# A change to a kernel

A Trainium2 kernel in raw Bass. Each change is traced through the code before it is run; then its result is given, and at the end why.

## The inputs

From the reference program:

~~~python
D_MODEL = 1024
BATCH = 1
SEQ = 256
DEPTH = 2
D_FF = 2816
EPS = 1e-6
FOURIER_GROUPS = 8
FOURIER_GROUP_DIM = 128
FOURIER_WIDTH = FOURIER_GROUPS * FOURIER_GROUP_DIM
DIL_PAIRS = ((128, 1), (512, 4), (2048, 16))
DIL_HEADS_PER_GROUP = 2
DIL_HEAD_DIM = 64
DIL_HEADS = DIL_HEADS_PER_GROUP * len(DIL_PAIRS)
DIL_WIDTH = DIL_HEADS * DIL_HEAD_DIM
DIL_OUT_WIDTH = DIL_HEADS_PER_GROUP * DIL_HEAD_DIM
DIFF_HEADS = 4
DIFF_HEAD_DIM = 64
DIFF_QK_WIDTH = DIFF_HEADS * 2 * DIFF_HEAD_DIM
DIFF_V_DIM = 2 * DIFF_HEAD_DIM
DIFF_V_WIDTH = DIFF_HEADS * DIFF_V_DIM
SUBLN_EPS = 1e-5
Q_BLOCK = 128
IN_WIDTH = FOURIER_WIDTH + 3 * DIL_WIDTH + 2 * DIFF_QK_WIDTH + DIFF_V_WIDTH
N_BRANCHES = 3
NUM_BUCKETS = 32
MAX_DISTANCE = 1024
N_BIAS_HEADS = DIL_HEADS + DIFF_HEADS
NEG_INF = -1e30
DEPTH_2 = 1
MOBA_HEADS = 8
MOBA_HEAD_DIM = 128
MOBA_WIDTH = MOBA_HEADS * MOBA_HEAD_DIM
MOBA_BLOCK = 256
MOBA_TOPK = 3
MOBA_QCHUNK = 32
ROPE_DIM = MOBA_HEAD_DIM // 4
ROPE_THETA = 500000.0
def setup_inputs(seed=0):
    out = dict(first_inputs(seed))
    for name, value in second_inputs(seed + 1).items():
        if name != "x":
            out[name + "_2"] = value
    return out
def setup_inputs(seed=0):
    import zlib
    import numpy as np
    out = dict(_drawn_inputs(seed))
    spreads = {}
    factors = {}
    for name, (base, spread) in spreads.items():
        noise = np.random.default_rng([zlib.crc32(name.encode()), seed]).standard_normal(out[name].shape)
        drawn = base * np.exp(spread * noise) if base else spread * noise
        out[name] = jnp.asarray(drawn.astype(out[name].dtype))
    for name, factor in factors.items():
        out[name] = (out[name] * factor).astype(out[name].dtype)
    return out
~~~

## The kernel

This version passes the check below. Parts that the changes do not touch are left out, as marked.

~~~python
import math
from contextlib import ExitStack
import concourse.bass as bass
from concourse import mybir
import numpy as np
F32 = mybir.dt.float32
U32 = mybir.dt.uint32
I32 = mybir.dt.int32
F32R = mybir.dt.float32r
ALU = mybir.AluOpType
ACT = mybir.ActivationFunctionType
AX = mybir.AxisListType
P = 128
# ... lines 14 to 16 left out
DC = D // P
LAYERS = 2
D_FF = 2816
FF_TILES = D_FF // P
UNIT = DC * P
TILE_UNITS = 3
TILE = TILE_UNITS * UNIT
RING = 4
BUFS = 4
# ... lines 26 to 28 left out
DIL_GROUPS, DIL_SLOTS, DH = 3, 2, 64
DIFF_HEADS = 4
BIAS_HEADS = DIL_GROUPS * DIL_SLOTS + DIFF_HEADS
# ... lines 32 to 34 left out
DIL_UNITS = DIL_SLOTS * TT
# ... lines 36 to 38 left out
VEC = 2 * TOK
# ... lines 40 to 45 left out
ADA = 6 * DC
# ... lines 47 to 52 left out
CAP = 64
PASSES = TOK // CAP
LAYER_STEPS, MOE_STEPS = 50, 2 * PAIRS + 1
# ... lines 56 to 75 stand in the diff
LP = 56
# ... lines 77 to 87 left out
AT_BIAS, AT_RING, AT_UNITS, AT_HS, AT_REST = 4384, 9504, 21792, 29984, 34080
SBUF_BASE, SBUF_FLOATS = 16512, 53208
def build(nc, stream, experts, x_in, konst_in, cpad_in, layer_in, lam_in, cols_in, relb_in, onehot_in, konst1_in,
          konst2_in, bias_rows, out):
    with ExitStack() as ctx:
        def sb(name, at, shape, dt=F32):
            assert at + math.prod(shape[1:]) <= SBUF_FLOATS, name
            return nc.alloc_sbuf_tensor_at(name, shape, dt, offset=SBUF_BASE + 4 * at)
        def rest(name, at, *shape, dt=F32):
            return sb(name, AT_REST + at, [P, *shape], dt)
# ... lines 98 to 101 left out
        mod = sb("mod", AT_MOD, [P, ADA])
# ... lines 103 to 112 left out
        ring = sb("ring", AT_RING, [P, RING, TILE])
        u_hi = [sb(f"u_hi{i}", AT_UNITS + 2 * i * UNIT, [P, UNIT], F32R) for i in range(BUFS)]
        u_lo = [sb(f"u_lo{i}", AT_UNITS + (2 * i + 1) * UNIT, [P, UNIT], F32R) for i in range(BUFS)]
# ... lines 116 to 136 left out
        S = [rest(f"S{i}", 11520 + 768 * i, 768) for i in range(3)]
        C_MAX, C_SUM, C_REC = (8, 10, 28), (12, 14, 30), (24, 26, 59)
        PT = rest("PT", 13824, 2, 768)
# ... lines 140 to 146 stand in the diff
        fraw = rest("fraw", 11520, 2, 2, TOK)
# ... lines 148 to 223 left out
        ps = ctx.enter_context(nc.psum_tensor("ps", [P, 8, 512], F32))
# ... lines 225 to 233 left out
        before = konst2[:, K2_BEFORE:K2_BEFORE + P]
# ... lines 235 to 246 left out
        FSUM = 7
# ... lines 248 to 250 left out
        tile_landed = [sem(f"tile_landed{i}") for i in range(RING)]
        unit_started, unit_hi, unit_lo = sem("unit_started"), sem("unit_hi"), sem("unit_lo")
        ada_used, ada_row, ada_cols, ada_taken = sem("ada_used"), sem("ada_row"), sem("ada_cols"), sem("ada_taken")
# ... lines 254 to 257 left out
        cpad_ready = sem("cpad_ready")
# ... lines 259 to 263 left out
        sq_ready, ssum_ready, std_ready = sem("sq_ready"), sem("ssum_ready"), sem("std_ready")
# ... lines 265 to 269 left out
        qk_taken, gates_scaled = sem("qk_taken"), sem("gates_scaled")
# ... lines 271 to 320 left out
        def unit_count(l, k, g=0):
            return l * LU + g * 12 + (k + 1)
# ... lines 323 to 333 stand in the diff
        IN_PART, OUT_PART = slice(0, 2 * DC * P), slice(2 * DC * P, TILE)
# ... lines 335 to 340 left out
        def in_rows(e, i):
            ring_slot, x = tile_place(e, i)
            return ring_slot[:, IN_PART] if x is None else extra_in[x][:, :]
# ... lines 344 to 355 left out
        def _(sp):
# ... lines 357 to 361 left out
            sp.dma_start(ring[:, 0, :], stream[0]).then_inc(tile_landed[0], 16)
            for s in range(1, RING):
                sp.dma_start(ring[:, s, :], stream[s]).then_inc(tile_landed[s], 16)
# ... lines 365 to 390 stand in the diff
                    extra_columns(1)
            def first_expert_tile(j):
                part = IN_PART if j < 4 else slice(0, TILE)
                sp.dma_start(slot(j)[:, part], experts[j][:, part]).then_inc(moe_landed[j], 16)
            wait_free(LAYERS, ST - RING)
            first_expert_tile(0)
            sp.wait_ge(gates_ready, LAYERS * DC + DC)
            first_expert_tile(4)
            sp.wait_ge(ys_ready, LAYERS * DC + DC)
            extra_rows(0)
            extra_columns(0)
            for j in range(1, RING):
                wait_free(LAYERS, ST - RING + j)
                first_expert_tile(j)
            sp.wait_ge(out_ready, LAYERS * OUTS + OUTS)
# ... lines 406 to 449 left out
        def _(pool):
            pool.dma_start(cols[:, :], cols_in).then_inc(konst1_landed, 16)
            pool.wait_ge(tile_landed[0], 16)
# ... lines 453 to 463 left out
            pool.wait_ge(scores_made, LAYERS * UNITS)
# ... lines 465 to 471 left out
            pool.wait_ge(out_ready, LAYERS * OUTS + OUTS)
# ... lines 473 to 475 left out
            diagonals(mod[:, 5 * DC:6 * DC])
# ... lines 477 to 481 left out
        def _(a):
# ... lines 483 to 489 stand in the diff
            def next_unit(l, k):
# ... lines 491 to 501 stand in the diff
                    nc.scalar.activation(sq[:, 2 * b:2 * b + 2, :], x[:, 2 * b:2 * b + 2, :], ACT.Square).then_inc(sq_ready, 1)
            def round_x(q, gain):
                for b in range(OUTS):
                    a.wait_ge(x_ready, q * OUTS + (b + 1))
                    for c in (2 * b, 2 * b + 1):
                        op = nc.scalar.activation(hs[:, c, 0, :], x[:, c, :], ACT.Copy, scale=lp_all[:, q // 3, gain + c:gain + c + 1])
                    op.then_inc(h_hi, 1)
                    nc.scalar.activation(sq[:, 2 * b:2 * b + 2, :], x[:, 2 * b:2 * b + 2, :], ACT.Square).then_inc(sq_ready, 1)
            def root(q, eps, bank=SSUM):
                a.wait_ge(ssum_ready, q + 1)
                nc.scalar.activation(std[:, 0:TOK], ps[:, bank, 0:TOK], ACT.Sqrt, bias=eps_col[eps],
                                     scale=1.0 / D).then_inc(std_ready, 1)
            def ffn(l, f):
                k0 = (FFN1, FFN2)[f]
                def move_gate(i, g=0):
                    a.wait_ge(gate_ready, f_count(l, f, i, g))
                    nc.scalar.activation(gu[:, (i - 1) % 4, 0, :], ps[:, 2 * (i % 2), TOK:2 * TOK], ACT.Copy).then_inc(gate_moved, 1)
                def move_up(i, g=0):
                    a.wait_ge(up_ready, f_count(l, f, i, g))
                    nc.scalar.activation(gu[:, (i - 1) % 4, 1, :], ps[:, 2 * (i % 2) + 1, TOK:2 * TOK], ACT.Copy).then_inc(up_moved, 1)
# ... lines 522 to 546 left out
                if l == 0 and f == 0:
                    a.wait_ge(cpad_landed, 16)
                    nc.scalar.activation(cpad[:, :, :], cpad[:, :, :], ACT.Silu).then_inc(cpad_ready, 1)
# ... lines 550 to 566 left out
            def first_unit(k):
                a.wait_ge(tile_landed[0], 16)
                nc.scalar.activation(u_hi[k][:, :], ring[:, 0, k * UNIT:(k + 1) * UNIT], ACT.Copy).then_inc(unit_hi, 1)
            def take_vec(g):
                a.wait_ge(vec_ready, g + 1)
                nc.scalar.activation(vecs[0:BIAS_HEADS, g, :], ps[0:BIAS_HEADS, VEC_BANKS[g], :], ACT.Copy).then_inc(vec_taken, 1)
# ... lines 573 to 584 left out
            for l in range(LAYERS):
                ffn(l, 0)
                round_x(l * 3 + 1, LP_MIX)
                def take_proj(r):
# ... lines 589 to 591 left out
                    if r < 2:
                        nc.scalar.activation(vc[:, t, :], ps[:, 4 + t, :], ACT.Copy, scale=f).then_inc(proj_taken, 1)
                    elif r < 4:
                        nc.scalar.activation(vb[:, t, :], ps[:, 6 + t, 0:384], ACT.Copy, scale=f)
                        nc.scalar.activation(a_tok[:, t, 0:P], ps[:, 6 + t, 384:512], ACT.Copy, scale=f).then_inc(proj_taken, 1)
                    else:
                        n = 512 - half * P
                        nc.scalar.activation(a_tok[:, t, P + half * 512:P + half * 512 + n], ps[:, 2 * half + t, 0:n],
                                             ACT.Copy, scale=f).then_inc(proj_taken, 1)
# ... lines 601 to 614 left out
                def take_pt(u):
                    a.wait_ge(pt_ready, l * UNITS + u + 1)
                    n = 768 if u < DIL_UNITS else 256
                    nc.scalar.activation(PT[:, u % 2, 0:n], ps[:, 4:6, :].rearrange("p a b -> p (a b)")[:, 0:n],
                                         ACT.Copy).then_inc(pt_taken, 1)
# ... lines 620 to 634 left out
                for u in range(UNITS + 1):
# ... lines 636 to 640 left out
                    if w == DIL_UNITS - 1:
                        a.wait_ge(ob_ready, l + 1)
                        nc.scalar.activation(obs[:, 0, :], ps[:, 6, 0:TOK], ACT.Copy).then_inc(ob_hi, 1)
                    if w >= DIL_UNITS and w % 2 == 1:
                        hh = (w - DIL_UNITS) // 2
                        a.wait_ge(oc_ready, l * DIFF_HEADS + hh + 1)
                        nc.scalar.activation(oc[:, hh, :], ps[:, 7 - hh % 2, 0:TOK], ACT.Copy).then_inc(oc_taken, 1)
# ... lines 648 to 738 left out
            for u in range(HEADS + 3):
# ... lines 740 to 742 left out
                if 2 <= u < HEADS + 2:
                    a.wait_ge(pt_ready, U0 + u - 1)
                    nc.scalar.activation(mPT[:, u % 2, :], ps[:, 4, 0:384], ACT.Copy).then_inc(pt_taken, 1)
                if u >= 3:
                    a.wait_ge(oa_ready, u - 2)
                    nc.scalar.activation(oas[:, u - 3, 0, :], ps[:, 6 + (u - 3) % 2, 0:TOK], ACT.Copy).then_inc(oa_hi, 1)
# ... lines 749 to 751 left out
                if u == HEADS - 1:
                    a.wait_ge(proj_ready, L * PROJ + 17)
                    nc.scalar.activation(glow[0:RANK, :], ps[0:RANK, 5, 0:TOK], ACT.Copy).then_inc(proj_taken, 1)
# ... lines 755 to 786 left out
            def round_merged2(m):
                a.wait_ge(merged_made, L * DC + m + 1)
                nc.scalar.activation(ms2[:, m, 0, :], mraw2[:, m % 2, :], ACT.Copy).then_inc(merged_hi, 1)
# ... lines 790 to 803 left out
            for i in range(GLA_HEADS):
                a.wait_ge(go_made, i + 1)
                nc.scalar.activation(gos[:, 2 * i:2 * i + 2, 0, :], go[:, 2 * i:2 * i + 2, :], ACT.Copy).then_inc(go_hi, 1)
# ... lines 807 to 811 left out
            for m in range(2, DC):
                k0 = SG0 + 4 * m
# ... lines 814 to 824 left out
            nc.scalar.activation(rlog[:, :], ps[:, 0, 0:TOK], ACT.Copy).then_inc(route_taken, 1)
            a.wait_ge(ssum_ready, Q + 3)
            nc.scalar.activation(std_tok, ps[:, 6, 0:TT], ACT.Sqrt, bias=eps_col[EPS2], scale=1.0 / D).then_inc(std_ready, 1)
            def take_htok(i):
                half, t = divmod(i, TT)
                a.wait_ge(htok_ready, i + 1)
                nc.scalar.activation(h_tok[:, t, half * 512:half * 512 + 512], ps[:, 2 + i, :], ACT.Copy, scale=rtok2[:, t:t + 1]).then_inc(htok_taken, 1)
# ... lines 832 to 842 left out
            nc.scalar.activation(total[:, :], ps[:, 1, 0:EXPERTS], ACT.Copy).then_inc(route_taken, 1)
            a.wait_ge(route_ready, 3)
            nc.scalar.activation(wtT[:, :], ps[:, 1, 0:TOK], ACT.Copy).then_inc(route_taken, 1)
            a.wait_ge(rows_ready, 2)
            for i, bank in enumerate((0, 7)):
                nc.scalar.activation(gate_rows[:, i * 512:(i + 1) * 512], ps[:, bank, :], ACT.Copy).then_inc(rows_taken, 1)
            for i, bank in enumerate((0, 7)):
                part = slice(i * CAP, (i + 1) * CAP)
                nc.scalar.activation(gate_half[part, :], ps[part, bank, :], ACT.Copy).then_inc(rows_taken, 1)
            a.wait_ge(flags_ready, 1)
            again = a.value_load(flags[0:1, 1:2], min_val=0, max_val=1)
            def take_places(n, b):
                a.wait_ge(placeT_ready, n + 1)
                nc.scalar.activation(placeT[:, b, :], ps[:, 5, 0:TOK], ACT.Copy).then_inc(placeT_taken, 1)
            def take_hidden(n, j):
                a.wait_ge(hid_ready, n * PAIRS + (j + 1))
                nc.scalar.activation(hid_tok[:, j % 2, :], ps[:, j % 2, 0:2 * P], ACT.Copy).then_inc(htok_copied, 1)
# ... lines 860 to 888 left out
            for i in range(2):
                nc.scalar.activation(norm_rows[:, i * 512:(i + 1) * 512], ps[:, (2, 5)[i], :], ACT.Copy).then_inc(rows_taken, 1)
# ... lines 891 to 900 left out
        @block.vector
# ... lines 902 to 913 stand in the diff
                v.wait_ge(rstd_ready, q + 1)
# ... lines 915 to 924 left out
            def low_x(q, gain, b):
                v.wait_ge(h_hi, q * OUTS + (b + 1))
                for c in (2 * b, 2 * b + 1):
                    op = nc.vector.scalar_tensor_tensor(out=hs[:, c, 1, :], in0=x[:, c, :], scalar=lp_all[:, q // 3, gain + c:gain + c + 1],
                                                        in1=hs[:, c, 0, :].bitcast(F32), op0=ALU.mult, op1=ALU.subtract)
                op.then_inc(h_ready, 1)
            def update(add, q, gain):
                for b in range(OUTS):
                    add(b).then_inc(x_ready, 1)
                    if gain is not None and b > 0:
# ... lines 935 to 942 stand in the diff
                                                        in1=cols[:, w:w + DC], op0=ALU.add, op1=ALU.mult))
                step(nc.vector.tensor_tensor(both_gain[:, :], modgain[:, 0:DC], cols[:, C_GFIN:C_GFIN + DC], ALU.mult))
            def ffn(l, f, gain):
                k0 = (FFN1, FFN2)[f]
# ... lines 947 to 956 left out
                def act_of(i, g=0):
# ... lines 958 to 966 left out
                    v.wait_ge(act_made, made(i, g, 5))
# ... lines 968 to 976 stand in the diff
                gate_of(1)
                low_unit(l, k0 + 6)
                act_of(1)
                low_unit(l, k0 + 7)
                with v.Fori(0, (FF_TILES - 2) // 4) as g:
                    for s in range(4):
                        kg = k0 + 5 + 3 * s
                        low_unit(l, kg + 3, g)
                        gate_of(2 + s, g)
                        low_unit(l, kg + 4, g)
                        act_of(2 + s, g)
                        low_unit(l, kg + 5, g)
                if l == LAYERS - 1 and f == 1:
                    modulate(known)
                low_unit(l, k0 + 68)
                def add(b):
                    v.wait_ge(down_done, l * 8 + (4 * f + b + 1))
                    xs = x[:, 2 * b:2 * b + 2, :]
# ... lines 995 to 1003 stand in the diff
# ... lines 1004 to 1006 left out
            def first_low(k):
                v.wait_ge(unit_hi, k + 1)
                nc.vector.tensor_tensor(u_lo[k][:, :], ring[:, 0, k * UNIT:(k + 1) * UNIT], u_hi[k][:, :].bitcast(F32), ALU.subtract).then_inc(unit_lo, 1)
# ... lines 1010 to 1020 left out
            for l in range(LAYERS):
# ... lines 1022 to 1027 stand in the diff
                    if r == 1:
# ... lines 1029 to 1039 left out
                    if r % 2:
                        p = r // 2
# ... lines 1042 to 1047 stand in the diff
                    step(nc.vector.tensor_scalar(small[:, 5:6], small[:, 2:3], lp_all[:, l, LP_LAMI:LP_LAMI + 1], None, ALU.add))
                    step(nc.vector.tensor_tensor(small[:, 4:5], small[:, 3:4], small[:, 5:6], ALU.subtract))
                def scores(u):
# ... lines 1051 to 1054 left out
                    if u < DIL_UNITS:
# ... lines 1056 to 1085 left out
                for c in range(DC - 1):
# ... lines 1087 to 1096 left out
                    if c == 5:
# ... lines 1098 to 1105 stand in the diff
                        probs(u + 2)
                    if u == DIL_UNITS + 1:
                        v.wait_ge(ob_hi, l + 1)
                        nc.vector.tensor_tensor(obs[:, 1, :], ps[:, 6, 0:TOK], obs[:, 0, :].bitcast(F32), ALU.subtract).then_inc(ob_taken, 1)
                low_unit(l, V20 + 2)
                for c in range(DC):
                    low_unit(l, V20 + c + 3)
                    if c == 4:
                        v.wait_ge(ostd_ready, l + 1)
                    if c >= 4:
                        part = std[:, (c - 4) * TOK:(c - 3) * TOK]
# ... lines 1117 to 1126 stand in the diff
                    sines, dst = fsin[:, j % 2, :, 0:P - 1], fraw[:, j % 2, :, :]
                    nc.vector.tensor_copy(dst[:, :, 0:COSINES:P], cosines[:, :, 0:COSINES:P])
                    nc.vector.tensor_tensor(dst[:, :, 1:P], cosines[:, :, 1:P], sines, ALU.add)
                    nc.vector.tensor_tensor(dst[:, :, TOK - 1:P:-1], cosines[:, :, 1:P], sines, ALU.subtract).then_inc(four_made, 1)
                def low_four(j):
                    v.wait_ge(four_hi, l * (FOURIER_GROUPS // 2) + j + 1)
                    nc.vector.tensor_tensor(fours[:, 2 * j:2 * j + 2, 1, :], fraw[:, j % 2, :, :], fours[:, 2 * j:2 * j + 2, 0, :].bitcast(F32),
                                            ALU.subtract).then_inc(four_ready, 1)
# ... lines 1135 to 1145 left out
                nc.vector.tensor_tensor(ocs[:, :, 1, :], oc[:, :, :], ocs[:, :, 0, :].bitcast(F32), ALU.subtract).then_inc(yc_ready, 1)
                def low_merged(m):
                    v.wait_ge(merged_hi, l * DC + m + 1)
                    nc.vector.tensor_tensor(ms[:, m, 1, :], mraw[:, m % 2, :], ms[:, m, 0, :].bitcast(F32), ALU.subtract).then_inc(merged_ready, 1)
                for m in range(DC):
# ... lines 1151 to 1157 left out
                    nc.vector.tensor_tensor(sg[:, m % 2, :, :], gates, by_token(3), ALU.mult).then_inc(gates_scaled, 1)
                    for j in range(-(-(37 * m + 24) // DC), -(-37 * (m + 1) // DC)):
                        low_unit(l, G0 + j + 3)
# ... lines 1161 to 1163 left out
                    step(nc.vector.tensor_tensor(sg[:, m % 2, :, :], sg[:, m % 2, :, :], branches, ALU.mult))
# ... lines 1165 to 1170 stand in the diff
                    v.wait_ge(out_ready, l * OUTS + b + 1)
# ... lines 1172 to 1174 left out
                ffn(l, 1, LP_FFN1 if l + 1 < LAYERS else None)
            extra_steps = step.k - first_k - LAYER_STEPS
            step.base = LAYERS * LAYER_STEPS + extra_steps
# ... lines 1178 to 1182 left out
            def low_h(c):
                v.wait_ge(h2_hi, c + 1)
                nc.vector.scalar_tensor_tensor(out=hs[:, c, 1, :], in0=h_raw[:, c, :], scalar=mod[:, c:c + 1], in1=hs[:, c, 0, :].bitcast(F32),
                                               op0=ALU.add, op1=ALU.subtract).then_inc(h2_ready, 1)
            raise_h(0)
            raise_h(1)
            for c in range(DC):
# ... lines 1190 to 1192 left out
                if c >= 2:
# ... lines 1194 to 1206 stand in the diff
            v.wait_ge(std_ready, Q + 2)
# ... lines 1208 to 1215 left out
            step(nc.vector.tensor_tensor(route_w[:, :, :], router, mod[:, 3 * DC:4 * DC].unsqueeze(2).to_broadcast([P, DC, EXPERTS]), ALU.mult))
# ... lines 1217 to 1235 left out
            def low_oa(i):
                v.wait_ge(oa_hi, i + 1)
                nc.vector.tensor_tensor(oas[:, i, 1, :], ps[:, 6 + i % 2, 0:TOK], oas[:, i, 0, :].bitcast(F32), ALU.subtract).then_inc(oa_taken, 1)
# ... lines 1239 to 1284 left out
            for i, s in enumerate((P,) + LEVELS):
# ... lines 1286 to 1292 left out
                nc.vector.tensor_tensor(gv_[:, :, 1, :], bv[:, :, 1, :], ref, ALU.subtract).then_inc(diff_ready, 1)
# ... lines 1294 to 1312 left out
            def low_go(i):
                cs = slice(2 * i, 2 * i + 2)
                v.wait_ge(go_hi, i + 1)
                nc.vector.tensor_tensor(gos[:, cs, 1, :], go[:, cs, :], gos[:, cs, 0, :].bitcast(F32), ALU.subtract).then_inc(gla_ready, 1)
# ... lines 1317 to 1334 left out
            def low_merged2(m):
                v.wait_ge(merged_hi, L * DC + m + 1)
                nc.vector.tensor_tensor(ms2[:, m, 1, :], mraw2[:, m % 2, :], ms2[:, m, 0, :].bitcast(F32), ALU.subtract).then_inc(merged_ready, 1)
# ... lines 1338 to 1344 left out
            for m in range(2, DC):
                k0 = SG0 + 4 * m
# ... lines 1347 to 1508 left out
        def _(pe):
# ... lines 1510 to 1516 left out
            def sum_partitions(q, bank=SSUM):
                pe.wait_ge(sqsum_ready, q + 1)
                mm_(ps[:, bank, 0:TOK], ones, sqsum[:, :], start=True, stop=True).then_inc(ssum_ready, 1)
# ... lines 1520 to 1525 left out
            def unit(l, k, g=0):
                pe.wait_ge(unit_lo, unit_count(l, k, g))
# ... lines 1528 to 1564 left out
            def ffn(l, f):
                k0 = (FFN1, FFN2)[f]
                def up_gate(i, k, g=0):
                    bank = 2 * (i % 2)
                    project_wide(l, k, bank, hs, g, h_count=l * 12 + (8 * f + 1) if i == 0 else None).then_inc(gate_ready, 1)
                    project_wide(l, k + 1, bank + 1, hs, g).then_inc(up_ready, 1)
                def down(i, k, g=0, first=False, last=False):
# ... lines 1572 to 1574 left out
                    for m in range(DC):
                        b = slice(m * P, (m + 1) * P)
                        mm = products(ps[:, DOWN + m // 2, m % 2 * TOK:(m % 2 + 1) * TOK], hi[:, b], lo[:, b], acts[:, a, 0, :], acts[:, a, 1, :],
# ... lines 1578 to 1608 stand in the diff
            pe.wait_ge(konst_landed, 16)
# ... lines 1610 to 1620 left out
            bias_vector(0)
# ... lines 1622 to 1628 stand in the diff
                        pe.wait_ge(rstd_ready, l * 3 + 2)
                    project(l, QK0 + 2 * r, ps[:, r % 4, 0:TOK], hs, h_count=l * 12 + 5 if r == 0 else None)
# ... lines 1631 to 1636 stand in the diff
                        mm.then_inc(rtok_ready, 1)
                pe.wait_ge(rtok_taken, l + 1)
                def logits(u):
# ... lines 1640 to 1642 left out
                    if u < DIL_UNITS:
# ... lines 1644 to 1648 left out
                    for i, (half, cq, ck) in enumerate(jobs):
                        rows = slice(half * DH, (half + 1) * DH)
# ... lines 1651 to 1690 left out
                for u in range(UNITS + 1):
# ... lines 1692 to 1695 left out
                    if u >= 1:
# ... lines 1697 to 1708 stand in the diff
                    if c == 1:
                        pe.wait_ge(osq_ready, l + 1)
# ... lines 1711 to 1718 stand in the diff
                    pe.wait_ge(dft1_taken, l * FOURIER_GROUPS + g + 1)
# ... lines 1720 to 1722 left out
                    at = half * TOK
                    mm_(ps[:, 2 + j % 2, at:at + COSINES], dch[:, 0, :], dft1[:, g % 2, 0:COSINES], start=True, stop=True)
                    mm = mm_(ps[:, 2 + j % 2, at + COSINES:at + TOK], dch[:, 1, :], dft1[:, g % 2, COSINES:TOK], start=True, stop=True)
                    if half:
                        mm.then_inc(dft2_ready, 1)
                for g in range(FOURIER_GROUPS):
# ... lines 1729 to 1733 left out
                    if g >= 1:
# ... lines 1735 to 1741 stand in the diff
                        if n % DC == 0:
                            pe.wait_ge(unit_lo, unit_count(l, G0 + n // DC))
                        k = layer_buffer(G0 + n // DC)
                        b = slice(n % DC * P, (n % DC + 1) * P)
                        x_hi, x_lo = (src[:, 0, :], src[:, 1, :]) if chunks == 1 else (src[:, c, 0, :], src[:, c, 1, :])
                        mm = products(dst, u_hi[k][:, b], u_lo[k][:, b], x_hi, x_lo, c == 0, c == chunks - 1, begin=n % DC == 0)
# ... lines 1748 to 1764 left out
                pe.wait_ge(merged_made, l * DC + DC - 1)
# ... lines 1766 to 1771 stand in the diff
                        mm = products(ps[:, DOWN + m // 2, m % 2 * TOK:(m % 2 + 1) * TOK], hi[:, b], lo[:, b], ms[:, c, 0, :], ms[:, c, 1, :],
                                      c == 0, c == DC - 1, begin=c == 0)
                    if m % 2:
# ... lines 1775 to 1788 stand in the diff
            def turn_pair(i):
# ... lines 1790 to 1793 left out
            for p in range(8):
# ... lines 1795 to 1803 stand in the diff
                    turn_pair(p - 1)
# ... lines 1805 to 1961 left out
            def rows(half, bank):
# ... lines 1963 to 1967 left out
            for t in range(TT):
                at = slice(2 * P + t * EXPERTS, 2 * P + (t + 1) * EXPERTS)
# ... lines 1970 to 1995 left out
            def expert_in(p, e, j, b):
                if j == 0:
                    pe.wait_ge(xg_taken, p * EXPERTS + e + 1)
                for k in range(2):
                    wait_tile(pe, p, e, 2 * j + k)
                    w = in_rows(e, 2 * j + k)
                    for c in range(PAIRS):
                        for h in range(2):
                            at = (2 * c + h) * 2 * P
# ... lines 2005 to 2027 left out
            def back(n, t, b, banks=(6, 7)):
# ... lines 2029 to 2033 left out
                for h in range(2):
                    rows = slice(h * CAP, (h + 1) * CAP)
# ... lines 2036 to 2056 left out
            def bias_sums():
# ... lines 2058 to 2060 left out
                for i in range(2 * TT):
                    rows = slice(32 * i, 32 * i + EXPERTS)
# ... lines 2063 to 2171 left out
def tiles_of(units):
    n = -(-len(units) // TILE_UNITS) * TILE_UNITS - len(units)
    units = np.concatenate([units, np.zeros((n, P, UNIT), np.float32)])
    return units.reshape(-1, TILE_UNITS, P, UNIT).transpose(0, 2, 1, 3).reshape(-1, P, TILE)
# ... lines 2176 to 2184 left out
def lay_out(i):
    ada = i["w_ada_2"][0].reshape(DC, P, -1, 384).transpose(2, 1, 0, 3).reshape(-1, P, TILE)
    parts = []
    for l in range(LAYERS):
# ... lines 2189 to 2193 left out
        units = np.concatenate([
# ... lines 2195 to 2198 left out
            units_of(np.concatenate([gate] + branch, 1).reshape(-1, P, P)),
# ... lines 2200 to 2207 stand in the diff
    low = np.pad(low, ((0, 0), (0, P - RANK)))
# ... lines 2209 to 2213 left out
    units = np.concatenate([by_input(mvw), *(units_of(by_output(w)) for w in (mq, mk, gq, gk, low, grw)), by_input(gvw),
# ... lines 2215 to 2221 stand in the diff
    for half in range(2):
# ... lines 2223 to 2226 left out
    layers, lam = np.zeros((P, LAYERS, LP), np.float32), np.zeros((P, LAYERS, 4 * DH), np.float32)
    for l in range(LAYERS):
# ... lines 2229 to 2254 left out
def kernel(**inputs):
# ... lines 2256 to 2260 left out
    rows = nc.dram_tensor("bias_rows", (BIAS_HEADS, P, VEC), F32, kind="Internal").ap()
# ... lines 2262 to 2265 left out
~~~

## The check

Each version is built for the chip and then run in the instruction-level simulator with its race detector on. The run must end, and the outputs must be finite and agree with the reference within bounds. A version can fail by a data race, a semaphore race, a deadlock, NaN or inf, wrong values, a read of memory that it has not written, or a refusal by the build. The simulator fills memory that was never written with NaN and refuses most reads of bytes that still belong to an earlier tile. The race detector takes semaphore waits and drains, with what follows from them, as order. Queue order serves between TensorE's matmuls and transposes, except in the row-tile case below; on another engine it does not order a compute instruction's write after an earlier compute instruction's read, whatever the distance. It also counts as data races, when nothing orders them, two engines on one PSUM bank and 32-partition quadrant, reads included; two matmuls from different row tiles of one tiling mode into one bank and quadrant; and two Pool instructions in which different Q7 cores both read or both write the same 16 partitions, the cores being counted from each operand's start partition. A wait on an engine's compute instruction covers its earlier compute instructions. Most reads of SBUF or PSUM bytes last written under another tensor's name are refused, padding included.

## Change 1, to the kernel above

~~~diff
--- before.py
+++ after.py
@@ -56,20 +56,22 @@
 ALPHA, LIMIT = 1.702, 7.0
 FFN1, QK0, V10, V20, G0, OUT0, FFN2 = 0, 66, 80, 88, 96, 133, 141
 LU = 207
-ADA_TILE0, ADA_TILES, ADA_COLS = 30, 7, 3
-LT = 76
+ADA_COLS = 3
+STARTS = (0, 75, 152)
 MQK0, GQK0, LOW0, GR0, GV0, SG0, SOUT0 = 8, 24, 32, 33, 41, 49, 81
 SU = 89
 ST = 32
-DENSE_TILES = LAYERS * LT + ST
-def layer_place(k):
-    first, tile = (0, 0) if k < QK0 else (QK0, 22) if k < 90 else (90, 37) if k < FFN2 else (FFN2, 54)
+SECTIONS = (((0, 0), (69, 25), (90, 32), (135, 49), (FFN2, 53)), ((0, 0), (3, 3), (69, 27), (90, 34), (135, 51), (FFN2, 55)))
+ADA_PLACES = ((0, 23), (0, 24), (0, 47), (0, 48), (0, 51), (0, 52), (1, 1), (1, 2), (1, 25), (1, 26), (1, 49), (1, 50), (1, 53), (1, 54), (2, 1), (2, 2))
+ADA_ROUNDS = (2, 10, 14, 16)
+def layer_place(l, k):
+    first, tile = max(at for at in SECTIONS[l] if at[0] <= k)
     return tile + (k - first) // TILE_UNITS, (k - first) % TILE_UNITS
 def second_place(k):
     return (0 if k < TILE_UNITS else 2 + k // TILE_UNITS), k % TILE_UNITS
 def layer_buffer(k):
     return (k if k < FFN2 else k + 1) % BUFS
-LAYER_LAST = {t: max(k for k in range(LU) if layer_place(k)[0] == t) for t in {layer_place(k)[0] for k in range(LU)}}
+LAYER_LAST = [{t: max(k for k in range(LU) if layer_place(l, k)[0] == t) for t in {layer_place(l, k)[0] for k in range(LU)}} for l in range(LAYERS)]
 SECOND_LAST = {t: max(k for k in range(SU) if second_place(k)[0] == t) for t in {second_place(k)[0] for k in range(SU)}}
 GLA_UNITS = ((34, 35, 36), (37, 38), (39, 40), (41, 42), (43, 44), (45, 46), (47, 48), ())
 LP_FFN1, LP_MIX, LP_FFN2, LP_BGATE, LP_SUBLN, LP_LAMI, LP_LAM = 0, 8, 16, 24, 48, 49, 51
@@ -140,7 +142,7 @@
         oc = rest("oc", 15360, DIFF_HEADS, TOK)
         ocs = rest("ocs", 16384, DIFF_HEADS, 2, TOK, dt=F32R)
         obs = rest("obs", 1024, 2, TOK, dt=F32R)
-        adaT = rest("adaT", 16384, ADA_TILES * 384)
+        adaT = rest("adaT", 16000, 8 * 384)
         quarters = rest("quarters", 19072, 32)
         fours = rest("fours", 4096, FOURIER_GROUPS, 2, TOK, dt=F32R)
         dft1 = rest("dft1", 8192, 2, TOK)
@@ -323,11 +325,12 @@
         def buffer_of(l, k):
             return k % BUFS if l == LAYERS else layer_buffer(k)
         def place_of(l, k):
-            return second_place(k) if l == LAYERS else layer_place(k)
+            t, pos = second_place(k) if l == LAYERS else layer_place(l, k)
+            return STARTS[l] + t, pos
         def f_count(l, f, i, g=0):
             return l * (2 * FF_TILES) + g * 4 + (f * FF_TILES + i + 1)
-        def landed_count(l, t, g=0):
-            return (l * (LT // RING) + g + (t // RING + 1)) * 16
+        def landed_count(t, g=0):
+            return (g + (t // RING + 1)) * 16
         def raw_unit(l, k):
             t, pos = place_of(l, k)
             return ring[:, t % RING, pos * UNIT:(pos + 1) * UNIT]
@@ -365,26 +368,22 @@
             sp.dma_start(cpad[:, :, :], cpad_in).then_inc(cpad_landed, 16)
             sp.dma_start(lamv[:, :, :], lam_in).then_inc(lam_landed, 16)
             def wait_free(l, t):
-                if l == LAYERS:
-                    if t in SECOND_LAST:
-                        sp.wait_ge(unit_lo, unit_count(l, SECOND_LAST[t]))
-                    else:
-                        sp.wait_ge(ada_used, l * ADA_TILES + t)
-                elif t in LAYER_LAST:
-                    sp.wait_ge(unit_lo, unit_count(l, LAYER_LAST[t]))
+                last = SECOND_LAST if l == LAYERS else LAYER_LAST[l]
+                if t in last:
+                    sp.wait_ge(unit_lo, unit_count(l, last[t]))
                 else:
-                    sp.wait_ge(ada_used, l * ADA_TILES + (t - ADA_TILE0 + 1))
-            for l in range(LAYERS):
-                for t in range(RING, LT + RING):
-                    wait_free(l, t - RING)
-                    sp.dma_start(ring[:, t % RING, :], stream[l * LT + t]).then_inc(tile_landed[t % RING], 16)
+                    sp.wait_ge(ada_used, ADA_PLACES.index((l, t)) + 1)
+            for t in range(RING, STARTS[LAYERS] + RING):
+                l = 1 if t - RING >= STARTS[1] else 0
+                wait_free(l, t - RING - STARTS[l])
+                sp.dma_start(ring[:, t % RING, :], stream[t]).then_inc(tile_landed[t % RING], 16)
             def extra_rows(i):
                 sp.dma_start(extra_in[i][:, :], experts[DC + i][:, IN_PART]).then_inc(extra_landed, 16)
             def extra_columns(i):
                 sp.dma_start(extra_out[i][:, :], experts[DC + i][:, OUT_PART]).then_inc(extra_landed, 16)
             for t in range(RING, ST):
                 wait_free(LAYERS, t - RING)
-                sp.dma_start(ring[:, t % RING, :], stream[LAYERS * LT + t]).then_inc(tile_landed[t % RING], 16)
+                sp.dma_start(ring[:, t % RING, :], stream[STARTS[LAYERS] + t]).then_inc(tile_landed[t % RING], 16)
                 if t == ST - 4:
                     sp.wait_ge(gates_ready, LAYERS * DC + 2)
                     extra_rows(1)
@@ -483,7 +482,7 @@
             def round_unit(l, k, g=0):
                 t, pos = place_of(l, k)
                 if pos == 0:
-                    a.wait_ge(tile_landed[t % RING], landed_count(l, t, g))
+                    a.wait_ge(tile_landed[t % RING], landed_count(t, g))
                 behind = 3 if l < LAYERS and FFN2 <= k < FFN2 + 3 else 4
                 a.wait_ge(unit_started, l * LU + g * 12 + (k + 6 - behind))
                 nc.scalar.activation(u_hi[buffer_of(l, k)][:, :], raw_unit(l, k), ACT.Copy).then_inc(unit_hi, 1)
@@ -491,11 +490,9 @@
                 if k < LU:
                     round_unit(l, k)
                 else:
-                    t, pos = layer_place(k - LU)
-                    if pos == 0:
-                        a.wait_ge(tile_landed[0], landed_count(l, LT))
+                    assert place_of(l + 1, k - LU)[1] > 0
                     a.wait_ge(unit_started, l * LU + (k + 2))
-                    nc.scalar.activation(u_hi[layer_buffer(k - LU)][:, :], raw_unit(l, k - LU), ACT.Copy).then_inc(unit_hi, 1)
+                    nc.scalar.activation(u_hi[layer_buffer(k - LU)][:, :], raw_unit(l + 1, k - LU), ACT.Copy).then_inc(unit_hi, 1)
             def squares(q, sq=sq):
                 for b in range(OUTS):
                     a.wait_ge(x_ready, q * OUTS + (b + 1))
@@ -902,12 +899,13 @@
         def _(v):
             step = Steps(v, dve_step)
             L, Q = LAYERS, LAYERS * 3
-            known = L * ADA_TILES * ADA_COLS
+            known = ADA_ROUNDS[2] * ADA_COLS
             def low_unit(l, k, g=0):
                 v.wait_ge(unit_hi, unit_count(l, k, g))
-                kk = k - LU if l < LAYERS and k >= LU else k
-                b = buffer_of(l, kk)
-                nc.vector.tensor_tensor(u_lo[b][:, :], raw_unit(l, kk), u_hi[b][:, :].bitcast(F32), ALU.subtract).then_inc(unit_lo, 1)
+                after = l < LAYERS and k >= LU
+                raw = raw_unit(l + 1, k - LU) if after else raw_unit(l, k)
+                b = layer_buffer(k - LU) if after else buffer_of(l, k)
+                nc.vector.tensor_tensor(u_lo[b][:, :], raw, u_hi[b][:, :].bitcast(F32), ALU.subtract).then_inc(unit_lo, 1)
             def recip_std(q):
                 v.wait_ge(std_ready, q + 1)
                 nc.vector.reciprocal(rstd[:, 0:TOK], std[:, 0:TOK]).then_inc(rstd_ready, 1)
@@ -935,8 +933,16 @@
                         low_x(q, gain, b - 1)
                 if gain is not None:
                     low_x(q, gain, OUTS - 1)
+            def turn_ada(n, bank):
+                v.wait_ge(ada_used, n + 1)
+                i = n - max((r for r in (0, *ADA_ROUNDS) if r <= n))
+                nc.vector.transpose(adaT[:, i * 384:(i + 1) * 384], ps[:, bank, 0:384]).then_inc(ada_row, 1)
+            def take_ada(r, bank):
+                first, end = (0, *ADA_ROUNDS)[r] * ADA_COLS, ADA_ROUNDS[r] * ADA_COLS
+                v.wait_ge(ada_cols, r + 1)
+                nc.vector.tensor_copy(mod[:, first:end], ps[:, bank, 384:384 + end - first]).then_inc(ada_taken, 1)
             def modulate(known):
-                v.wait_ge(ada_taken, L)
+                v.wait_ge(ada_taken, 3)
                 step(nc.vector.tensor_tensor(mod[:, 0:known], mod[:, 0:known], cols[:, C_BADA:C_BADA + known], ALU.add))
                 for n, (sc, w) in enumerate(((DC, C_N1), (4 * DC, C_N2))):
                     step(nc.vector.scalar_tensor_tensor(out=modgain[:, n * DC:(n + 1) * DC], in0=mod[:, sc:sc + DC], scalar=1.0,
@@ -968,9 +974,16 @@
                     nc.vector.tensor_tensor(acts[:, s, 1, :], gu[:, s, 1, :], acts[:, s, 0, :].bitcast(F32), ALU.subtract).then_inc(act_ready, 1)
                 if f == 1:
                     low_unit(l, k0 + 2)
-                low_unit(l, k0 + 3)
+                if l == 0 and f == 0:
+                    low_unit(l, k0 + 3)
                 sum_squares(l * 3 + 2 * f)
+                if l > 0 or f > 0:
+                    for i in range(2):
+                        turn_ada((6 if f == 0 else 4 + 8 * l) + i, 2 + i)
+                    low_unit(l, k0 + 3)
                 low_unit(l, k0 + 4)
+                if l == LAYERS - 1 and f == 1:
+                    take_ada(2, 7)
                 gate_of(0)
                 low_unit(l, k0 + 5)
                 act_of(0)
@@ -995,9 +1008,6 @@
                     return nc.vector.scalar_tensor_tensor(out=xs, in0=ps[:, DOWN + b, :].rearrange("p (a b) -> p a b", b=TOK), scalar=0.5,
                                                           in1=xs, op0=ALU.mult, op1=ALU.add)
                 update(add, l * 3 + 2 * f + 1, gain)
-            def turn_ada(l, i, bank):
-                v.wait_ge(ada_used, l * ADA_TILES + i + 1)
-                nc.vector.transpose(adaT[:, i * 384:(i + 1) * 384], ps[:, bank, 0:384]).then_inc(ada_row, 1)
             v.wait_ge(konst_landed, 16)
             step(nc.vector.tensor_reduce(quarters[:, :], ident.rearrange("p (a b) -> p b a", b=32), AX.X, ALU.add))
             for i in range(OUTS):
@@ -1022,6 +1032,9 @@
                 step.base, step.k = l * LAYER_STEPS, first_k
                 ffn(l, 0, LP_MIX)
                 for r in range(QK_CHUNKS):
+                    if r == 0:
+                        for i in range(2):
+                            turn_ada(8 * l + i, 3 - 2 * i)
                     low_unit(l, QK0 + r + 3)
                     if r == 0:
                         sum_squares(l * 3 + 1)
@@ -1042,6 +1055,8 @@
                         v.wait_ge(qk_ready, l * (QK_CHUNKS // 2) + p + 1)
                         nc.vector.tensor_tensor(qk[:, 2 * p:2 * p + 2, :], ps[:, p % 4, :].rearrange("p (a b) -> p a b", b=TOK), by_token(2),
                                                 ALU.mult).then_inc(qk_taken, 1)
+                    if r == 3:
+                        take_ada(l, 3)
                 def set_lambda():
                     v.wait_ge(lamexp_ready, l + 1)
                     step(nc.vector.tensor_scalar(small[:, 6:7], lp_all[:, l, LP_SUBLN:LP_SUBLN + 1], lp_all[:, l, LP_LAMI + 1:LP_LAMI + 2], None, ALU.mult))
@@ -1098,8 +1113,6 @@
                         probs(1)
                 set_lambda()
                 for u in range(UNITS):
-                    if DIL_UNITS + 1 <= u:
-                        turn_ada(l, u - (DIL_UNITS + 1), 5)
                     if u + 3 < UNITS:
                         scores(u + 3)
                     if u + 2 < UNITS:
@@ -1117,10 +1130,6 @@
                         step(nc.vector.reciprocal(part, part))
                         nc.vector.scalar_tensor_tensor(out=oc[:, c - 4, :], in0=oc[:, c - 4, :], scalar=small[:, 6:7], in1=part,
                                                        op0=ALU.mult, op1=ALU.mult).then_inc(oc_made, 1)
-                    if c == 3:
-                        v.wait_ge(ada_cols, l + 1)
-                        nc.vector.tensor_copy(mod[:, l * (ADA_TILES * ADA_COLS):(l + 1) * (ADA_TILES * ADA_COLS)],
-                                              ps[:, 5, 384:384 + ADA_TILES * ADA_COLS]).then_inc(ada_taken, 1)
                 def combine_four(j):
                     v.wait_ge(sines_taken, l * (FOURIER_GROUPS // 2) + j + 1)
                     cosines = ps[:, 2 + j % 2, :].rearrange("p (a b) -> p a b", b=TOK)
@@ -1165,6 +1174,8 @@
                     step(nc.vector.tensor_tensor(sg[:, m % 2, 0, :], sg[:, m % 2, 0, :], sg[:, m % 2, 1, :], ALU.add))
                     nc.vector.tensor_tensor(mraw[:, m % 2, :], sg[:, m % 2, 0, :], sg[:, m % 2, 2, :], ALU.add).then_inc(merged_made, 1)
                 low_merged(DC - 1)
+                for i in range(2):
+                    turn_ada(8 * l + 2 + i, i)
                 for m in range(DC - 1):
                     low_unit(l, OUT0 + m + 3)
                 def add(b):
@@ -1194,13 +1205,13 @@
                     low_unit(L, c - 2 + 3)
                 if c == 3:
                     for i in range(2):
-                        turn_ada(L, i, (3, 0)[i])
+                        turn_ada(14 + i, (3, 0)[i])
             v.wait_ge(sq_ready, (Q + 1) * OUTS + OUTS)
             for n in (4, 2):
                 step(nc.vector.tensor_tensor(sq_plain[:, 0:n, :], sq_plain[:, 0:n, :], sq_plain[:, n:2 * n, :], ALU.add))
             nc.vector.tensor_tensor(sqsum[:, :], sq_plain[:, 0, :], sq_plain[:, 1, :], ALU.add).then_inc(sqsum_ready, 1)
             low_unit(L, DC - 2 + 3)
-            v.wait_ge(ada_cols, L + 1)
+            v.wait_ge(ada_cols, 4)
             nc.vector.tensor_tensor(mod[:, known:ADA], ps[:, 3, 384:384 + ADA - known], cols[:, C_BADA + known:C_BADA + ADA],
                                     ALU.add).then_inc(ada_taken, 1)
             low_unit(L, DC - 1 + 3)
@@ -1578,31 +1589,45 @@
                                       first and m % 2 == 0, last, begin=m == 0)
                         if last and m % 2:
                             mm.then_inc(down_done, 1)
+                first_ada = None if l == 0 and f == 0 else 6 if f == 0 else 4 + 8 * l
+                if first_ada is not None:
+                    for i in range(2):
+                        ada_tile(first_ada + i, 2 + i)
+                    pe.wait_ge(ada_row, first_ada)
                 up_gate(0, k0)
                 if l == 0 and f == 0:
                     bias_vector(2)
                     bias_vector(3)
                 sum_partitions(l * 3 + 2 * f, FSUM)
+                if l == LAYERS - 1 and f == 1:
+                    ada_sums(2, FSUM)
                 if l == 0 and f == 0:
                     pe.wait_ge(vec_taken, 2)
+                else:
+                    pe.wait_ge(ada_row, first_ada + 2)
                 up_gate(1, k0 + 2)
                 if l == 0 and f == 0:
                     pe.wait_ge(vec_taken, 4)
+                if l == LAYERS - 1 and f == 1:
+                    pe.wait_ge(ada_taken, 3)
                 down(0, k0 + 4, first=True)
                 with pe.Fori(0, (FF_TILES - 2) // 4) as g:
                     for s in range(4):
                         up_gate(2 + s, k0 + 5 + 3 * s, g)
                         down(1 + s, k0 + 7 + 3 * s, g)
                 down(FF_TILES - 1, k0 + 65, last=True)
-            def ada_tile(l, tile, bank):
-                pe.wait_ge(tile_landed[tile % RING], landed_count(l, tile))
+            def ada_tile(n, bank):
+                l, tile = ADA_PLACES[n]
+                tile = STARTS[l] + tile
+                pe.wait_ge(tile_landed[tile % RING], landed_count(tile))
                 w = ring[:, tile % RING, :].rearrange("p (a b) -> p a b", b=384)
                 for i in range(2):
                     for q in range(4):
                         mm = mm_(ps[32 * q:32 * q + 32, bank, 0:384], cpad[:, 2 * q + i, :], w[:, 2 * q + i, :], start=i == 0, stop=i == 1)
                 mm.then_inc(ada_used, 1)
-            def ada_sums(n, bank, rows):
-                pe.wait_ge(ada_row, rows + n)
+            def ada_sums(i, bank):
+                n = ADA_ROUNDS[i] - (0, *ADA_ROUNDS)[i]
+                pe.wait_ge(ada_row, ADA_ROUNDS[i])
                 for r in range(4):
                     mm = mm_(ps[32 * r:32 * r + 32, bank, 384:384 + n * ADA_COLS], quarters[:, :], adaT[:, 32 * r:n * 384:P], start=True, stop=True)
                 mm.then_inc(ada_cols, 1)
@@ -1622,7 +1647,15 @@
             bias_vector(1)
             for l in range(LAYERS):
                 ffn(l, 0)
+                if l == 0:
+                    pe.wait_ge(cpad_ready, 1)
+                for i in range(2):
+                    ada_tile(8 * l + i, 3 - 2 * i)
                 for r in range(QK_CHUNKS // 2):
+                    if r == 1:
+                        pe.wait_ge(ada_row, 8 * l + 2)
+                    if r == 3:
+                        pe.wait_ge(ada_taken, l + 1)
                     if r >= 4:
                         pe.wait_ge(qk_taken, l * (QK_CHUNKS // 2) + r - 3)
                     if r == SSUM:
@@ -1631,6 +1664,8 @@
                     project(l, QK0 + 2 * r + 1, ps[:, r % 4, TOK:2 * TOK], hs).then_inc(qk_ready, 1)
                     if r == 0:
                         sum_partitions(l * 3 + 1)
+                    if r == 1:
+                        ada_sums(l, 3)
                     if r == SSUM:
                         for t in range(TT):
                             mm = nc.tensor.transpose(ps[:, 7, t * P:(t + 1) * P], rstd[:, t * P:(t + 1) * P], ident)
@@ -1697,12 +1732,6 @@
                         weighted_values(u - 1)
                     if u + DIL_UNITS < UNITS:
                         logits(u + DIL_UNITS)
-                    if DIL_UNITS <= u < DIL_UNITS + ADA_TILES:
-                        if u == DIL_UNITS:
-                            pe.wait_ge(cpad_ready, 1)
-                        else:
-                            pe.wait_ge(ada_row, l * ADA_TILES + (u - DIL_UNITS))
-                        ada_tile(l, ADA_TILE0 + u - DIL_UNITS, 5)
                 pe.wait_ge(scores_made, l * UNITS + UNITS)
                 for c in range(DC):
                     project_tok(l, V20 + c, c, 0, (512, 384), c == DC - 1)
@@ -1711,8 +1740,6 @@
                         for i in range(2):
                             mm = mm_(ps[:, 6 + i, :], ones, sq[:, 2 * i:2 * i + 2, :], start=True, stop=True)
                         mm.then_inc(ossum_ready, 1)
-                    if c == 2:
-                        ada_sums(ADA_TILES, 5, l * ADA_TILES)
                 pe.wait_ge(proj_taken, l * PROJ + PROJ)
                 pe.wait_ge(konst1_landed, 2 * 16)
                 def dft_channels(g):
@@ -1735,7 +1762,6 @@
                         dft_channels(g - 1)
                 dft_channels(FOURIER_GROUPS - 1)
                 pe.wait_ge(pt_taken, l * UNITS + UNITS)
-                pe.wait_ge(ada_taken, l + 1)
                 def branch(m, at, dst, src, chunks):
                     for c in range(chunks):
                         n = 37 * m + at + c
@@ -1766,6 +1792,10 @@
                 for m in range(DC):
                     hi, lo = unit(l, OUT0 + m)
                     for c in range(DC):
+                        if m == 0 and c == DC - 1:
+                            pe.wait_ge(gates_scaled, l * DC + DC)
+                            for i in range(2):
+                                ada_tile(8 * l + 2 + i, i)
                         if m == 0:
                             pe.wait_ge(merged_ready, l * DC + c + 1)
                         b = slice(c * P, (c + 1) * P)
@@ -1775,14 +1805,14 @@
                         mm.then_inc(out_ready, 1)
                 ffn(l, 1)
             L, Q = LAYERS, LAYERS * 3
-            ada_tile(L, 1, 3)
+            ada_tile(14, 3)
             sums(Q)
-            ada_tile(L, 2, 0)
+            ada_tile(15, 0)
             R0 = L * PROJ
             for c in range(DC):
                 project_tok(L, c, c, 4, (512, 512), c == DC - 1, h_count=c + 1)
                 if c == 4:
-                    ada_sums(2, 3, L * ADA_TILES)
+                    ada_sums(3, 3)
             pe.wait_ge(sqsum_ready, Q + 1)
             mm_(ps[:, SSUM, 0:TOK], ones, sqsum[:, :], start=True, stop=True).then_inc(ssum_ready, 1)
             pe.wait_ge(konst2_landed, 16)
@@ -1795,9 +1825,9 @@
                 if p >= 4:
                     pe.wait_ge(proj_taken, R0 + 4 + p - 3)
                 if p == 0:
-                    pe.wait_ge(ada_row, L * ADA_TILES + 2)
+                    pe.wait_ge(ada_row, 16)
                 if p == 3:
-                    pe.wait_ge(ada_taken, L + 1)
+                    pe.wait_ge(ada_taken, 4)
                 project(L, MQK0 + 2 * p, ps[:, p % 4, 0:TOK], hs)
                 project(L, MQK0 + 2 * p + 1, ps[:, p % 4, TOK:2 * TOK], hs).then_inc(proj_ready, 1)
                 if p >= 1:
@@ -2200,8 +2230,14 @@
             units_of(by_output(i["w_out"][l])),
             ffn_units(i["w_ffn2_gate"][l], i["w_ffn2_up"][l], i["w_ffn2_down"][l])])
         assert len(units) == LU
-        cut = [tiles_of(units[a:b]) for a, b in ((0, QK0), (QK0, 90), (90, FFN2), (FFN2, LU))]
-        parts += cut[:2] + [ada[l * ADA_TILES:(l + 1) * ADA_TILES]] + cut[2:]
+        tiles = np.empty((STARTS[l + 1] - STARTS[l], P, TILE), np.float32)
+        edges = [k for k, _ in SECTIONS[l]] + [LU]
+        for (k, t), end in zip(SECTIONS[l], edges[1:]):
+            tiles[t:t + (end - k) // TILE_UNITS] = tiles_of(units[k:end])
+        for n, (at, t) in enumerate(ADA_PLACES):
+            if at == l:
+                tiles[t] = ada[n]
+        parts.append(tiles)
     w_in = i["w_in_2"][0]
     cut = np.cumsum([0, D, D, D, 512, 512, D, D, RANK, D, D])
     mq, mk, mvw, gq, gk, gvw, grw, low, ga, gb = (w_in[:, a:b] for a, b in zip(cut[:-1], cut[1:]))
@@ -2215,7 +2251,7 @@
                             np.stack(merge), units_of(by_output(i["w_out_2"][0]))])
     assert len(units) == SU
     t = tiles_of(units)
-    parts += [t[:1], ada[LAYERS * ADA_TILES:], t[1:]]
+    parts += [t[:1], ada[14:], t[1:]]
     w_exp = i["w_exp_in_2"][0]
     experts = np.empty((EXPERTS, DC, P, 3, DC, P), np.float32)
     ins = experts[:, :, :, 0:2].reshape(EXPERTS, PAIRS, 2, P, PAIRS, 2, 2 * P)
~~~

### Trace

1. Hunks, in order.
- Constants: `STARTS`, `SECTIONS`, `ADA_PLACES`, `ADA_ROUNDS`; `layer_place` and `LAYER_LAST` per layer.
- `adaT`: now at rest 16000, 3072 floats.
- `place_of`, `landed_count`: global tile numbers.
- SP: `wait_free` and the stream loop; `unit_lo`, `ada_used`, `tile_landed`.
- ACT `round_unit`, `next_unit`: new counts, an assertion, one wait dropped.
- DVE: `known`, `low_unit`; new `turn_ada`, `take_ada`; `modulate` waits `ada_taken` 3.
- DVE calls: banks 2, 3 and 7 in `ffn`, 3 and 1 in QK, 0 and 1 before OUT; bank-5 blocks removed; final counts.
- PE: `ada_tile`, `ada_sums` at the matching places; bank-5 blocks removed; final counts 16 and 4.
- `lay_out`: tiles placed by section.

2. Stream layout. Layer 0: units 0-68 in tiles 0-22, ada 23-24, 69-89 in 25-31, 90-134 in 32-46, ada 47-48, 135-140 in 49-50, ada 51-52, 141-206 in 53-74: 75 tiles. Layer 1: units 0-2 in tile 0, ada 1-2, 3-68 in 3-24, ada 25-26, then 27-33, 34-48, ada 49-50, 51-52, ada 53-54, 55-76: 77 tiles, and 75+77 = 152. Section lengths 69, 21, 45, 6, 66, 3 divide by 3, so `tiles_of` pads nothing and every tile of `np.empty` is filled. In the second part `ada[14:]` lands at tiles 153, 154, matching (2,1), (2,2).

3. Do the `Fori` bodies still address the right slot? A trip is 12 units, 4 tiles, the same slot. FFN1 body units run from k0+8 to k0+67 at g=4, inside one section in both layers. In FFN2 the last body unit is k=160, g=4: layer 0 gives tile 59+16 = 75, position 1, which is unit 1 of layer 1; layer 1 gives 75+61+16 = 152. `landed_count` for k=159, g=4 is (4+14+1)·16 = 304, and tile 75 is the 19th in slot 3: 304. `low_unit(l, 209)` maps to unit 2, position 2. The calls of `next_unit` are left out; for 209 the assertion holds.

4. Counts. `turn_ada` and `ada_tile` both run n = 0,1 (QK), 2,3 (OUT), 4,5 (FFN2), 6,7 (FFN1 of layer 1), 8,9, 10,11, 12,13, 14,15, in order. `ada_cols` and `ada_taken` reach 1, 2 at the two QK phases, 3 in the last FFN2, 4 at the end. `mod` columns: 0:6, 6:30, 30:42, 42:48; `known` = 42 as before. For round 1, `adaT[:, 32*r:3072:128]` has 24 columns against output 384:408. Consistent throughout.

5. Can the ring of 4 lock? Tiles 23, 24 need tiles 19, 20 free (units up to 62), lowered before the FFN ends. At OUT, tiles 47, 48 need units up to 128; the merge loop lowers up to G0+36+3 = 135, in tile 49, which needs only unit 131. PE issues `ada_tile` 2, 3 ahead of the `merged_ready` wait for c=7, and DVE turns them after `low_merged(DC - 1)`. Tiles 51, 52 need `ada_used` 3, 4, already given. Tiles 76, 77 need units 200 and 203. In QK, PE at r=3 waits `ada_taken`; DVE's `take_ada` at r==3 needs `ada_cols` and `qk_ready` from PE's r=1 and unit 72, whose buffer unit 68 left at r=1. No cycle appears.

6. `adaT` spans 16000-19072, ending where `quarters` begins, and now overlaps `oc` (15360-16384) as well as `ocs`. Each slot read by `ada_sums` is written by `turn_ada` first, behind `pe.wait_ge(ada_row, ADA_ROUNDS[i])`. Rewrites of slot 0 at n=2, 10, 14 wait `ada_used`, which covers the earlier `ada_sums` and the branch reads of `ocs`. Round 1 lives from OUT of layer 0 to QK of layer 1, across two FFNs; the offsets of `gu`, `acts` and `sq` are left out, so an overlap cannot be tested.

7. QK banks 3 and 1. `ada_tile` follows `down(FF_TILES - 1)`; the waits inside `down` are left out, though it consumes `acts`, made from the last gate and up banks. Bank 1 is rewritten at r=1 after `ada_row` 8l+2; `ada_sums(l, 3)` follows the same wait; bank 3 is rewritten at r=3 after `ada_taken`. `cpad_ready` is kept for l=0. The value of `SSUM` is left out.

8. OUT banks 0, 1 and FFN banks 2, 3. `pe.wait_ge(gates_scaled, l * DC + DC)` precedes `ada_tile`; the banks behind `gates` are left out. The open group in bank `DOWN` is untouched, since a start clears bits in its own bank only. `up_gate(0)` writes banks 0, 1 after `ada_row` ≥ `first_ada` (4, 12); `up_gate(1)` writes banks 2, 3 after `first_ada + 2`. Those two waits close both rewrites.

9. Bank 7 in the last FFN2 (l=1, f=1, q=5). PE runs `sum_partitions(5, FSUM)`, writing `ps[:, 7, 0:TOK]` and raising `ssum_ready` to 6. ACT's `root` waits `ssum_ready` ≥ q+1 and reads `ps[:, bank, 0:TOK]` on all 128 partitions, then raises `std_ready`. The call with the FFN bank is left out, but `root` is a printed consumer of `ssum_ready` and no hunk alters it. PE's next instructions are now `ada_sums(2, FSUM)`: four matmuls into `ps[32r:32r+32, 7, 384:396]`, one per quadrant. What orders them against ACT's read? Their only wait is `ada_row` ≥ 14, raised by `turn_ada(13)`. DVE issues that right after `sum_squares(5)`, with only a wait on `ada_used`; it depends neither on `ssum_ready` nor on `std_ready`. Nothing known to PE follows `root(5)`, since `root` itself starts only after the matmul just before. In the other direction, `root` waits on neither `ada_cols` nor `ada_taken`. The columns are disjoint, but the Trainium skill's page "PSUM — Partial Sum Buffer" states that two engines on one bank and quadrant collide even on different columns. The pair is unordered on every schedule.

10. A second pair in that bank: `take_ada(2, 7)` reads `ps[:, 7, 384:396]` on DVE after `ada_cols` ≥ 3, ahead of `gate_of(0)`. Its preceding wait, `unit_hi` for unit k0+4, orders it only if ACT rounds that unit after `root`, and ACT's order is left out. `pe.wait_ge(ada_taken, 3)` protects only the later `down(0)`.

11. Operands and removed blocks. The DVE copy has one PSUM input and an fp32 SBUF output; matmul outputs start on quadrant boundaries inside one bank. The removed waits (`ada_row`, `ada_used`, `ada_cols`, `ada_taken`) guarded bank 5 and `adaT` in attention, which ada no longer uses there; `ada_cols` ordered DVE after PE's c=2 projection, and what else leaned on that is not printed.

12. Weighing. Layout, counts and ring progress hold. An overlap with round 1 of `adaT`, or `SSUM` meeting bank 1 or 3, would be met earlier but rests on unseen lines. The PE write to bank 7 against ACT's `root` read in layer 1's second FFN has no order on any schedule. The run is expected to reach that point and fail with a PSUM bank conflict reported as a data race.

Verdict before the run: it fails with a data race (chance of passing: 7 in 100).

### Result

The version failed with a data race.

~~~text
PsumBankConflict: PSUM bank conflict (core 0): PE WRITE(ps) and the earlier Activation READ(ps) both use PSUM bank 7, partitions 0-31, and nothing orders them: the earlier instruction is Activation instruction #836 and engine PE is only synchronized with Activation instructions through #831.
Prior Instruction I-2206 : ACT Activation wait:S[ssum_ready]>=6 out=[dt.float32@std_74_set:[[1024, 128], [1, 256]]] in=[dt.float32@ps_set+3584:[[4096, 128], [1, 256]], dt.float32@konst_54_set+384:[[392, 128], [1, 1]], 0.0009765625, 0] func=ActivationFunctionType.Sqrt  update:S[std_ready]++1
Current Instruction I-12370 :  PE Matmult wait:S[ada_row]>=14 out=[dt.float32@ps_set+3968:[[4096, 32], [1, 12]]] in=[dt.float32@adaT_99_set:[[3072, 128], [128, 12]], dt.float32@quarters_100_set:[[32, 128], [1, 32]]] start_tensor_calc=True stop_tensor_calc=True tile_size=(128, 32) tile_position=(0, 0) 
~~~

## Trying a fix

Step 9 already found this fault. I-2206 is `root(5)`, reading bank 7 after `ssum_ready` 6; I-12370 is the first matmul of `ada_sums(2, FSUM)`, held only by `ada_row` 14. PE must also wait for `std_ready` 6 there, which orders step 10's DVE read through `ada_cols` too.

~~~diff
--- before.py
+++ after.py
@@ -1601,4 +1601,5 @@
                 sum_partitions(l * 3 + 2 * f, FSUM)
                 if l == LAYERS - 1 and f == 1:
+                    pe.wait_ge(std_ready, l * 3 + 2 * f + 1)
                     ada_sums(2, FSUM)
                 if l == 0 and f == 0:
~~~

`root(5)` raises `std_ready` to 6 on completion, so the matmuls and then `take_ada(2, 7)` follow its read. The message shows `root(5)` already issued before PE reached this matmul, so it needs nothing from beyond the new wait and a deadlock is unlikely. The earlier ada rounds passed the detector. The risk left is what the fault hid: the rest of the last FFN, and `adaT` at its lower offset in the second part, where overlapping tensors are left out. Chance of passing: 84 in 100.

The patched version passed the check.

The run confirms that waiting for `std_ready` 6 removes the reported race and leaves no deadlock; the patched version was not run on a chip. The patch cures the fault and keeps the whole change. It gives up an overlap: in layer 1's second FFN, PE holds `ada_sums(2, FSUM)`, and `up_gate(1, k0 + 2)` behind it, until `root` has ended. That this wait also orders `take_ada(2, 7)` was not tested alone.

## Why change 1 failed

The rule is from the Trainium skill's page "PSUM — Partial Sum Buffer": two engines may not touch one bank and quadrant unordered, even at disjoint columns. Before the change no printed PE write to that bank directly followed the sum; the waits inside `down` are left out.

A chip would be harmed when the two overlap, which no wait prevents: by that page the run ends with status 1004 and colliding reads mostly return wrong data (not run on a chip).

The trace in hindsight. Step 9 decided it. It took the bank of the FFN's `root` call from left-out lines; the message confirms it. Steps 3, 6, 7, 8, 10 and 11 also leaned on left-out lines. The patched version adds only one wait to the change, so its run clears, for the simulator, the doubts about `adaT` overlapping in round 1 and `SSUM` meeting bank 1 or 3. The second pair of step 10, `take_ada(2, 7)` against `root`, was not reached in the failing run and stays unproven as a fault there; in the patched version `std_ready` and then `ada_cols` order it.

To carry over. When a change puts a new matmul output into spare columns of a PSUM bank, list every other engine's access to that bank and quadrant and find what orders each against the new write and, where the engines differ, against its reader: a semaphore wait or a drain, with what follows from it. Disjoint columns give no protection.
